# A change to a kernel

A Trainium2 kernel in raw Bass. Each change is traced through the code before it is run; then its result is given, and at the end why.

## The inputs

From the reference program:

~~~python
D_MODEL = 2048
BATCH = 1
SEQ = 256
DEPTH = 1
GRID_W = 64
CTX_LEN = 256
EPS = 1e-6
M_HEADS = 8
M_HEAD_DIM = 128
M_WIDTH = M_HEADS * M_HEAD_DIM
M_CHUNK = 128
CONV_K = 5
F_BIAS_LO = 3.0
F_BIAS_HI = 6.0
A_HEADS = 8
A_HALF_DIM = 64
A_V_DIM = 2 * A_HALF_DIM
A_WIDTH = A_HEADS * A_V_DIM
Q_BLOCK = 128
ROPE_BASE = 10000.0
P_HEADS = 8
N_KEYS = 128
N_EXPERTS = N_KEYS * N_KEYS
P_KEY_DIM = 256
P_TOPK = 16
TOKEN_BLOCK = 128
IN_SIZES = (M_WIDTH, M_WIDTH, M_WIDTH, M_WIDTH, 4 * M_HEADS, A_WIDTH, A_WIDTH, A_WIDTH, D_MODEL, D_MODEL)
P_IN = sum(IN_SIZES)
GATE_OFFSET = 4 * M_WIDTH
DEPTH_2 = 2
GLA_HEADS = 4
GLA_DK = D_MODEL // 16
GLA_DV = D_MODEL // 8
GLA_LOWRANK = 16
GLA_TAU = 16.0
GLA_CHUNK = 64
FOX_HEADS = 8
FOX_DH = D_MODEL // 16
FOX_W = FOX_HEADS * FOX_DH
FOX_BLOCK = 128
S5_WIDTH = D_MODEL
S5_GROUP_CH = 16
S5_GROUPS = S5_WIDTH // S5_GROUP_CH
S5_STATE = 64
N_EVEN = (DEPTH_2 + 1) // 2
N_ODD = DEPTH_2 // 2
AB_IN = sum(AB_SIZES)
def setup_inputs(seed=0):
    out = dict(first_inputs(seed))
    for name, value in second_inputs(seed + 1).items():
        if name != "x":
            out[name + "_2"] = value
    return out
def setup_inputs(seed=0):
    import zlib
    import numpy as np
    out = dict(_drawn_inputs(seed))
    spreads = {}
    factors = {'norm1_w': 8.0,
     'conv_b': 8.0,
     'm_norm_w': 8.0,
     'lambdas': 5.681,
     'a_norm_w': 8.0,
     'norm2_w': 8.0,
     'w_pq': 2.993,
     'expert_u': 3.36,
     'expert_v': 2.983,
     'ab_norm_g_2': 6.401,
     'gla_alpha_b_2': 37.712,
     'gla_head_g_2': 47.542,
     'fox_f_b_2': 5.645,
     'c_norm_g_2': 47.564,
     's5_lambda_re_2': 64.0,
     's5_lambda_im_2': 41.736,
     's5_log_step_2': 44.0,
     's5_b_re_2': 58.272,
     's5_b_im_2': 58.856,
     's5_c_re_2': 58.496,
     's5_c_im_2': 58.936,
     'glu_b_2': 64.0,
     'final_norm_g_2': 31.779}
    for name, (base, spread) in spreads.items():
        noise = np.random.default_rng([zlib.crc32(name.encode()), seed]).standard_normal(out[name].shape)
        drawn = base * np.exp(spread * noise) if base else spread * noise
        out[name] = jnp.asarray(drawn.astype(out[name].dtype))
    for name, factor in factors.items():
        out[name] = (out[name] * factor).astype(out[name].dtype)
    return out
~~~

## The kernel

This version passes the check below. Parts that the changes do not touch are left out, as marked.

~~~python
import itertools
import math
from contextlib import ExitStack, contextmanager
import numpy as np
import concourse.bass as bass
from concourse import mybir
F32 = mybir.dt.float32
U32 = mybir.dt.uint32
F32R = mybir.dt.float32r
ALU = mybir.AluOpType
ACT = mybir.ActivationFunctionType
AX = mybir.AxisListType
P = 128
D = 2048
KT = D // P
T = 256
IT = T // P
# ... lines 18 to 25 left out
        self.before = None
    @contextmanager
    def stage(self):
        stack, mine = ExitStack(), []
        def sem(name):
            mine.append(stack.enter_context(self.nc.semaphore(name)))
            return mine[-1]
        with self.nc.Block() as block:
            if self.before:
                @block.sync
                def _(sp):
                    for s in self.before[1]:
                        sp.sem_clear(s)
            yield block, sem
        if self.before:
            self.before[0].close()
        self.before = (stack, mine)
class Chain:
    def __init__(self, eng, sem):
        self.eng, self.sem, self.n, self.turn = eng, sem, 0, 0
    def __call__(self, ins):
        ins.then_inc(self.sem, 1)
        self.n += 1
        self.eng.wait_ge(self.sem, self.turn + self.n)
# ... lines 50 to 59 left out
def stream_buffers(sb, name, stack, slots=SLOTS):
# ... lines 61 to 148 left out
def stream(st, nc, name, w, segments, buffers, banks, hooks=None, small=()):
# ... lines 150 to 161 left out
        small_in, chain = sem(f"{name}_small_in"), sem(f"{name}_chain")
# ... lines 163 to 170 left out
        def _(sp):
            for dst, src in small:
                sp.dma_start(dst, src).then_inc(small_in, 16)
            for h in range(halves):
                hooks.sp_step(sp, h)
                if h >= slots:
                    sp.wait_ge(split_done, h - slots + 1)
                sp.dma_start(ring[:, h % slots, :], w[h // 2][:, (h % 2) * HALF:(h % 2 + 1) * HALF]).then_inc(unit_in[h % slots], 16)
# ... lines 179 to 207 left out
                                    nc.tensor.matmul(banks[s][:, :].rearrange("p (a t) -> p a t", a=2), fast(weights[0]), fast(seg["both"](k)),
                                                     start=(k == 0), stop=(k == KT - 1), skip_group_check=True)
                                    mm = nc.tensor.matmul(banks[s][:, 0:T], fast(weights[1]), fast(seg["both"](k)[:, 0, :]),
                                                          start=False, stop=(k == KT - 1), skip_group_check=True)
# ... lines 212 to 316 left out
H = 8
# ... lines 318 to 321 left out
        def sb(name, shape):
            return own.enter_context(nc.sbuf_tensor(name, shape, F32))
        squares = sb("mod_squares", [P, KT, 512])
        rows = sb("mod_rows", [P, 2, 512])
# ... lines 326 to 337 left out
        small_in, x_in = sem("mod_small_in"), sem("mod_x_in")
# ... lines 339 to 341 left out
        silu_done, rows_done, turned = sem("mod_silu_done"), sem("mod_rows_done"), sem("mod_turned")
        mean_done, root_done, chain = sem("mod_mean_done"), sem("mod_root_done"), sem("mod_chain")
# ... lines 344 to 393 left out
                    mm = nc.tensor.transpose(banks[2 + g][:, i * P:(i + 1) * P], rows[:, g, i * P:(i + 1) * P], con["ident"])
# ... lines 395 to 434 left out
        self.nc, self.t, self.con, self.rows_in, self.groups, self.base = nc, t, con, con["mod_rows_in"], groups, base
        self.rows, self.acc, self.c_silu, self.found, self.product = rows, acc, c_silu, found, product
# ... lines 437 to 483 left out
        self.nc, self.t, self.sums, self.brow, self.banks, self.con = nc, t, sums, brow, banks, con
        self.q, self.k, self.ones_of_v, self.cols = b["q"], b["k"], b["v"][:, :, :, P:P + 1], cols
        self.given, self.rows = b["gate_rows"], b["gate_rows"][0:8, :].rearrange("p (d t) -> p d t", d=2)
        late = b["z"][:, :, :].rearrange("p i n -> p (i n)")
        self.conv_q, self.conv_k, self.swapped, self.turned = late[:, 0:T], late[:, T:3 * T], late[:, 3 * T:4 * T], late[:, 4 * T:5 * T]
# ... lines 489 to 497 left out
        self.cols_done, self.cols_out, self.chain, self.achain = sem("gate_cols_done"), sem("gate_cols_out"), sem("gate_chain"), sem("gate_act_chain")
# ... lines 499 to 521 left out
            mm = self.nc.tensor.matmul(self.banks[4 + j][0:8, :], self.con["ident"][0:32, 8 * j:8 * j + 8], self.given[:, :], start=True, stop=True)
        mm.then_inc(self.picked, 1)
    def gate_columns(self, pe):
        ident, out = self.con["ident"], self.banks[4]
# ... lines 526 to 574 left out
        nc, sums = self.nc, self.sums
# ... lines 576 to 579 left out
        link = Chain(gp, self.gchain)
# ... lines 581 to 589 left out
        nc, link, banks = self.nc, self.link, self.banks
# ... lines 591 to 622 left out
        nc, link = self.nc, self.link
# ... lines 624 to 643 left out
        self.link = Chain(dve, self.chain)
    def dve_step(self, dve, u):
        sums, v = self.sums, u - self.AT_V
# ... lines 647 to 674 left out
        def sb(name, shape):
            return own.enter_context(nc.sbuf_tensor(name, shape, F32))
        bias = sb("in_bias", [P, 32])
# ... lines 678 to 688 left out
        sums = ModulationSums(nc, t, con, (2, 3), 0, rows, acc, c_silu, modc2, 0, found, product)
# ... lines 690 to 699 left out
        def sb(name, shape):
            return own.enter_context(nc.sbuf_tensor(name, shape, F32))
        mask = sb("ml_mask", [P, 2, 2, T])
        sel = sb("ml_sel", [8, 8, P])
# ... lines 704 to 707 left out
        small_in, scores, bent = sem("ml_small_in"), sem("ml_scores"), sem("ml_masked_done")
        exps, weighted, values, out_done = sem("ml_exps"), sem("ml_weighted"), sem("ml_values"), sem("ml_out_done")
        chain = sem("ml_chain")
# ... lines 711 to 715 left out
        def _(sp):
            sp.dma_start(mask[:, :, :, :], t["c_mmask"]).then_inc(small_in, 16)
            sp.dma_start(sel[:, :, :], t["c_sel"]).then_inc(small_in, 16)
# ... lines 719 to 721 left out
            def score(h):
                if h >= 2:
                    pe.wait_ge(weighted, 4 * (h - 1))
                for j in range(4):
                    nc.tensor.matmul(S(h, j), b["k"][:, h, j * P:(j + 1) * P], b["q"][:, h, :], start=True, stop=True)
                nc.tensor.matmul(G(h)[:, :], sel[:, h, :], g["rows"][:, :, :].rearrange("p d t -> p (d t)"), start=True, stop=True).then_inc(scores, 1)
# ... lines 728 to 795 left out
        def sb(name, shape):
            return own.enter_context(nc.sbuf_tensor(name, shape, F32))
# ... lines 798 to 802 left out
        mx = sb("da_max", [P, 2, 2])
        sums = sb("da_sums", [P, 2, 2])
        pT = sb("da_probs_t", [P, 2, 512])
        small_in, scores, maxed, exps = sem("da_small_in"), sem("da_scores"), sem("da_maxed"), sem("da_exps")
        mixed, turned, turned_out, values, out_done = sem("da_mixed"), sem("da_turned"), sem("da_turned_out"), sem("da_values"), sem("da_out_done")
        lam_sum, lam_exp, chain = sem("da_lam_sum"), sem("da_lam_exp"), sem("da_chain")
        N = H * IT
        scale = 64.0 ** -0.5
        @block.sync
        def _(sp):
            sp.dma_start(lam4[:, :, :], t["lambdas"]).then_inc(small_in, 16)
        @block.tensor
        def _(pe):
            def score(n):
                h, i = divmod(n, IT)
                if n >= 2:
                    pe.wait_ge(exps, 2 * (n - 1))
                for m in range(2):
                    r = slice(64 * m, 64 * m + 64)
                    mm = nc.tensor.matmul(banks[2 * (n % 2) + m][:, :], b["q"][r, 8 + h, i * P:(i + 1) * P], b["k"][r, 8 + h, :], start=True, stop=True)
                mm.then_inc(scores, 1)
            def turn(n):
                pe.wait_ge(mixed, n + 1)
                if n >= 2:
                    pe.wait_ge(turned_out, n - 1)
                for j in range(4):
                    mm = nc.tensor.transpose(banks[4 + n % 2][:, j * P:(j + 1) * P], probs[:, n % 2, 0, j * P:(j + 1) * P], con["ident"])
                mm.then_inc(turned, 1)
            def value(n):
                h, i = divmod(n, IT)
                pe.wait_ge(turned_out, n + 1)
                if n >= 2:
                    pe.wait_ge(out_done, n - 1)
                for j in range(4):
                    mm = nc.tensor.matmul(banks[6 + n % 2][:, 0:P], pT[:, n % 2, j * P:(j + 1) * P], b["v"][:, j, 8 + h, 0:P], start=(j == 0), stop=(j == 3))
                mm.then_inc(values, 1)
# ... lines 839 to 875 left out
            def maxima(n):
                dve.wait_ge(scores, n + 1)
                for m in range(2):
                    link(nc.vector.reduce_max(mx[:, n % 2, m:m + 1], banks[2 * (n % 2) + m][:, :], axis=AX.X))
                nc.vector.tensor_single_scalar(mx[:, n % 2, :], mx[:, n % 2, :], -scale, ALU.mult).then_inc(maxed, 1)
# ... lines 881 to 888 left out
            def keep(n):
                h, i = divmod(n, IT)
                dve.wait_ge(values, n + 1)
                nc.vector.tensor_copy(oa[:, i, h, :], banks[6 + n % 2][:, 0:P]).then_inc(out_done, 1)
# ... lines 893 to 907 left out
            mm = nc.tensor.transpose(banks[first_bank + n % 2][:, j * P:(j + 1) * P], parts[4 * n + j], con["ident"])
# ... lines 909 to 911 left out
        def sb(name, shape):
            return own.enter_context(nc.sbuf_tensor(name, shape, F32))
# ... lines 914 to 917 left out
        small_in, squared, mean_done, root_done = sem("mo_small_in"), sem("mo_squared"), sem("mo_mean_done"), sem("mo_root_done")
        sig_done, d_done, m_done, chain, gchain = sem("mo_sig_done"), sem("mo_d_done"), sem("mo_m_done"), sem("mo_chain"), sem("mo_gchain")
        turned, emptied, inv_done = sem("mo_turned"), sem("mo_emptied"), sem("mo_inv_done")
        src = (hm, oa)
        @block.sync
        def _(sp):
            sp.dma_start(wm[:, :], t["m_norm_w"]).then_inc(small_in, 16)
            sp.dma_start(wa[:, :], t["a_norm_w"]).then_inc(small_in, 16)
        @block.scalar
        def _(act):
            for s in range(2):
                nc.scalar.activation(sq[:, s, :, :], src[s][:, :, :, :].rearrange("p i h d -> p (i h) d"), ACT.Square).then_inc(squared, 1)
            nc.scalar.activation(z[:, :, :], z[:, :, :], ACT.Sigmoid).then_inc(sig_done, 1)
            act.wait_ge(mean_done, 1)
            nc.scalar.activation(ms[:, :, :], ms[:, :, :], ACT.Sqrt).then_inc(root_done, 1)
            for n in range(8):
                act.wait_ge(turned, n + 1)
                nc.scalar.activation(yT[:, 2 * n:2 * n + 2, :], banks[n % 2][:, :].rearrange("p (f t) -> p f t", f=2), ACT.Copy).then_inc(emptied, 1)
# ... lines 936 to 953 left out
        def _(gp):
            link = Chain(gp, gchain)
            gp.wait_ge(small_in, 32)
            link(nc.gpsimd.tensor_single_scalar(wa[:, :], wa[:, :], 1.0 - LAM_INIT, ALU.mult))
            gp.wait_ge(inv_done, 1)
            flat = oa[:, :, :, :].rearrange("p i h d -> p (i h) d")
            link(nc.gpsimd.tensor_tensor(flat, flat, ms[:, 1, :].unsqueeze(2).broadcast_to([P, IT * H, P]), ALU.mult))
            nc.gpsimd.tensor_tensor(flat, flat, wa[:, :].unsqueeze(1).broadcast_to([P, IT * H, P]), ALU.mult).then_inc(d_done, 1)
        @block.tensor
        def _(pe):
            parts = [src[s][:, i, f, :] for s in range(2) for f in range(H) for i in range(IT)]
            def ready(pe, n):
                if n == 0:
                    pe.wait_ge(m_done, 1)
                if n == 4:
                    pe.wait_ge(d_done, 1)
            turn_to_columns(pe, nc, banks, 0, parts, con, ready, turned, emptied)
class RowNorm:
    def __init__(self, nc, name, bank, src, dst, gain, con, root, squares, gain_of=None, shift=None):
        self.nc, self.name, self.bank, self.src, self.dst, self.gain = nc, name, bank, src, dst, gain
# ... lines 974 to 976 left out
        self.chain, self.scaled, self.shifted = sem(f"{self.name}_chain"), sem(f"{self.name}_scaled"), sem(f"{self.name}_shifted")
# ... lines 978 to 983 left out
        nc, link = self.nc, Chain(dve, self.chain)
# ... lines 985 to 1021 left out
        nc, link, x2 = self.nc, Chain(dve, self.chain), self.dst
# ... lines 1023 to 1038 left out
        self.link = link
# ... lines 1040 to 1048 left out
        self.nc, self.name, self.src, self.total, self.squares = nc, name, src, total, squares
# ... lines 1050 to 1082 left out
        def _(sp):
            for q in range(4):
                sp.wait_ge(norm.scaled, 4 * q + 4)
                sp.dma_start(out[:, 4 * q:4 * q + 4, :], xT[:, 4 * q:4 * q + 4, :]).then_inc(stored, 16)
            sp.wait_ge(stored, 64)
        @block.scalar
        def _(act):
            norm.act_root(act)
        @block.tensor
        def _(pe):
            norm.pe(pe)
        @block.vector
        def _(dve):
            norm.dve_root(dve)
            for q in range(4):
                norm.dve_scale(dve, q)
            dve.wait_ge(norm.scaled, KT)
E8 = 8
TOPK = 16
NKEYS = 128
class Selection:
    def __init__(self, nc, sb, scores, idxs, gates):
        self.nc, self.scores, self.idxs, self.gates = nc, scores, idxs, gates
# ... lines 1106 to 1110 left out
        self.chain, self.selected = sem(f"{prefix}_chain"), sem(f"{prefix}_selected")
# ... lines 1112 to 1116 left out
        nc, link = self.nc, Chain(dve, self.chain)
# ... lines 1118 to 1134 left out
        sums = cand[:, :, :].rearrange("p a b -> p (a b)")
# ... lines 1136 to 1178 left out
    def score(self, pe):
        pe.wait_ge(self.keys_in, 32)
        pe.wait_ge(self.q_free, RING + 2)
        for tile in range(IT):
            for f in range(2):
                mm = self.nc.tensor.matmul(self.bank[:, (2 * tile + f) * P:(2 * tile + f + 1) * P], self.q[:, f, tile * P:(tile + 1) * P], self.keys[:, f, :],
                                           start=True, stop=True)
        mm.then_inc(self.scored, 1)
# ... lines 1187 to 1201 left out
def peer_experts(st, nc, t, banks, h2, q, keys, vb, h2tm, selection, idxs, gates, con, xT, g2):
# ... lines 1203 to 1206 left out
    def sb(name, shape, dt=F32):
        return own.enter_context(nc.sbuf_tensor(name, shape, dt))
# ... lines 1209 to 1214 left out
    with st.stage() as (block, sem):
# ... lines 1216 to 1236 left out
            def stage(which, n, i, tile):
                gp.sem_inc(passed, 1)
                nc.gpsimd.tensor_copy(staged[which][:, tile, :], idxs[:, tile, bass.ds(i * TOPK, TOPK)]).then_inc(staged_done, 1)
                gp.wait_ge(staged_done, n)
# ... lines 1241 to 1326 left out
        def _(act):
# ... lines 1328 to 1357 left out
            for k, e in enumerate(by_pe):
                act.wait_ge(v_used, LAST + k - 3)
                nc.scalar.activation(diag[:, k % 4, :], con["ident"], ACT.Copy, scale=wts[:, 1, e:e + 1]).then_inc(diag_done, 1)
                if k == 3:
                    for b in range(4):
                        nc.scalar.activation(ytm[:, 0, b * 512:(b + 1) * 512], banks[b][:, :], ACT.Copy).then_inc(copied, 1)
        @block.tensor
        def _(pe):
# ... lines 1366 to 1377 left out
            def step(n, i, tile):
                for e in range(TOPK):
# ... lines 1380 to 1382 left out
                    for b in range(4):
                        mm = nc.tensor.matmul(banks[4 * tile + b][:, :], diag[:, e % 4, :], vb[:, s, b * 512:(b + 1) * 512], start=False, stop=False,
                                              skip_group_check=True)
# ... lines 1386 to 1390 left out
            def turn(tile, parts, done):
                for b in parts:
                    pe.wait_ge(done, b + 1)
                    for f in range(4 * b, 4 * b + 4):
                        mm = nc.tensor.transpose(banks[4 * tile + b][:, (f % 4) * P:(f % 4 + 1) * P], ytm[:, tile, f * P:(f + 1) * P], con["ident"])
                    mm.then_inc(turned, 1)
            for k, e in enumerate(by_pe):
                row = last_row(pe, e)
                pe.wait_ge(diag_done, LAST + k + 1)
                for b in range(4):
                    mm = nc.tensor.matmul(banks[4 + b][:, :], diag[:, k % 4, :], row[:, b * 512:(b + 1) * 512], start=False, stop=False,
                                          skip_group_check=True)
# ... lines 1403 to 1407 left out
G = 4
SUB = 16
NB = T // SUB
class SplitAndLogs(SplitFirst):
# ... lines 1412 to 1418 left out
    def bind(self, sem, segments):
        super().bind(sem, segments)
        self.narrow_done, self.narrow_out, self.ups, self.sized, self.sizes = sem("gl_narrow_done"), sem("gl_narrow_out"), sem("gl_ups"), sem("gl_sized"), sem("gl_sizes")
        self.achain, self.chain = sem("gl_achain"), sem("gl_chain")
# ... lines 1423 to 1439 left out
    def act_step(self, act, u):
        nc, x, mag, fx = self.nc, self.x, self.mag, self.fx
        _, _, alpha_b, forget_b = self.small
        if u == self.second:
            self.alink = Chain(act, self.achain)
            act.wait_ge(self.narrow_done, 1)
            nc.scalar.activation(self.low[:, :], self.banks[4][0:16, 0:T], ACT.Copy).then_inc(self.narrow_out, 1)
            nc.scalar.activation(fx[:, 0, :], self.banks[4][32:40, 0:T], ACT.Identity, bias=forget_b[:, 0:1]).then_inc(self.narrow_out, 1)
# ... lines 1448 to 1458 left out
        if u == self.first + 4:
            nc.scalar.activation(mag[:, :, :], mag[:, :, :], ACT.Ln, bias=1.0).then_inc(self.sizes, 1)
            nc.scalar.activation(fx[:, 1, :], fx[:, 1, :], ACT.Ln, bias=1.0).then_inc(self.sizes, 1)
    def dve_step(self, dve, u):
        nc, x, mag, fx, la, fr, ones = self.nc, self.x, self.mag, self.fx, self.la, self.fr, self.ones
# ... lines 1464 to 1472 left out
        if u == self.first + 6:
            for n in range(4):
                self.link(nc.vector.tensor_tensor_scan(la[:, n, :], ones[:, :], x[:, n, :], 0.0, ALU.mult, ALU.add))
        if u == self.first + 7:
            self.link(nc.vector.tensor_single_scalar(fx[:, 0, :], fx[:, 0, :], 0.0, ALU.min))
# ... lines 1478 to 1484 stand in the diff
        place = sb("ga_place", [P, SUB, P])
        diag_mask = sb("ga_diag_mask", [P, P])
        dq = sb("ga_dq", [P, G, T])
        qd = sb("ga_qd", [P, G, T])
        kd = sb("ga_kd", [P, 3, G, T])
        pair = sb("ga_pair", [P, 3, G * NB, SUB])
        at = sb("ga_at", [P, 2, G, T])
        small_in, dq_in, dq_out, q_done = sem("ga_small_in"), sem("ga_dq_in"), sem("ga_dq_out"), sem("ga_q_done")
        kexp, kdone, kused = sem("ga_kexp"), sem("ga_kdone"), sem("ga_kused")
        diff, pexp, pdone, pused = sem("ga_diff"), sem("ga_pexp"), sem("ga_pdone"), sem("ga_pused")
# ... lines 1495 to 1506 stand in the diff
                j = m - 1
                act.wait_ge(diff, j + 1)
                nc.scalar.activation(pair[:, j % 3, :, j:SUB], pair[:, j % 3, :, j:SUB], ACT.Exp).then_inc(pexp, 1)
                if m >= 4:
                    act.wait_ge(kused, m - 3)
# ... lines 1512 to 1519 stand in the diff
            d4 = dq[:, :, :].rearrange("p g (m s) -> p g m s", s=SUB)
            nc.gpsimd.tensor_copy(d4[:, :, 0, :], gp_la[:, :, 0, :]).then_inc(dq_in, 1)
            for h in range(G):
                ins = nc.gpsimd.tensor_tensor(d4[:, h, 1:, :], gp_la[:, h, 1:, :], gp_la[:, h, 0:NB - 1, SUB - 1:SUB].broadcast_to([P, NB - 1, SUB]), ALU.subtract)
# ... lines 1524 to 1528 left out
            for m in range(1, NB):
                gp.wait_ge(kexp, G * m)
                nc.gpsimd.tensor_tensor(kd[:, m % 3, :, 0:SUB * m], kd[:, m % 3, :, 0:SUB * m], k[:, :, 0:SUB * m], ALU.mult).then_inc(kdone, 1)
        @block.vector
        def _(dve):
# ... lines 1534 to 1536 left out
            def difference(j):
                if j >= 3:
                    dve.wait_ge(pused, j - 2)
                n = SUB - j
                nc.vector.tensor_tensor(pair[:, j % 3, :, j:SUB], b3[:, :, j:SUB], b3[:, :, j:j + 1].broadcast_to([P, G * NB, n]), ALU.subtract).then_inc(diff, 1)
            def products(j):
                n = SUB - j
# ... lines 1544 to 1557 stand in the diff
                for g2 in range(2):
                    heads = banks[g2][:, :].rearrange("p (g t) -> p g t", g=2)
                    own_half = slice(jt * P, (jt + 1) * P)
                    link(nc.vector.tensor_tensor(at[:, jt, 2 * g2:2 * g2 + 2, own_half], heads[:, :, own_half],
                                                 diag_mask[:, :].unsqueeze(1).broadcast_to([P, 2, P]), ALU.mult))
            dve.wait_ge(kused, NB - 1)
            for jt in range(2):
                for g2 in range(2):
                    between = banks[2 + 2 * jt + g2][:, :].rearrange("p (g t) -> p g t", g=2)
                    own_half = slice(jt * P, (jt + 1) * P)
                    dst = at[:, jt, 2 * g2:2 * g2 + 2, own_half]
                    link(nc.vector.tensor_tensor(dst, dst, between[:, :, own_half], ALU.add))
                    if jt == 0:
                        link(nc.vector.tensor_copy(at[:, 0, 2 * g2:2 * g2 + 2, P:T], between[:, :, P:T]))
            dve.sem_inc(at_done, 1)
# ... lines 1573 to 1582 stand in the diff
            for j in range(SUB):
                pe.wait_ge(pdone, j + 1)
                for g2 in range(2):
                    out = banks[g2][:, :].rearrange("p (m s) -> p m s", s=SUB)[:, :, j:SUB]
                    mm = nc.tensor.matmul(out, place[:, j, :], pair[:, j % 3, g2 * 2 * NB:(g2 + 1) * 2 * NB, j:SUB], start=(j == 0), stop=(j == SUB - 1),
                                          skip_group_check=True)
                mm.then_inc(pused, 1)
                m = j + 1
                if m < NB:
                    pe.wait_ge(kdone, m)
                    for h in range(G):
                        cols = slice((h % 2) * T + SUB * m, (h % 2) * T + SUB * (m + 1))
                        n = min(P, SUB * m)
                        mm = nc.tensor.matmul(banks[2 + h // 2][0:n, cols], kd[:, m % 3, h, 0:n], qd[:, h, SUB * m:SUB * (m + 1)], start=True, stop=True)
                        if SUB * m > P:
# ... lines 1598 to 1716 stand in the diff
            return own.enter_context(nc.sbuf_tensor(name, shape, F32))
        wg = sb("ao_w", [P, 1024])
        sq = sb("ao_sq", [P, IT * G, 256])
        ms = sb("ao_ms", [P, IT * G])
        small_in, squared, mean_done, root_done = sem("ao_small_in"), sem("ao_squared"), sem("ao_mean_done"), sem("ao_root_done")
        g_done, f_done, chain, turned, emptied = sem("ao_g_done"), sem("ao_f_done"), sem("ao_chain"), sem("ao_turned"), sem("ao_emptied")
# ... lines 1723 to 1726 left out
        def _(sp):
            sp.dma_start(wg[:, :], t["head_g"]).then_inc(small_in, 16)
        @block.scalar
        def _(act):
            nc.scalar.activation(sq[:, :, :], o3, ACT.Square).then_inc(squared, 1)
            act.wait_ge(mean_done, 1)
            nc.scalar.activation(ms[:, :], ms[:, :], ACT.Sqrt).then_inc(root_done, 1)
            for n in range(8):
                act.wait_ge(turned, n + 1)
                nc.scalar.activation(mixed[:, 2 * n:2 * n + 2, :], banks[n % 2][:, :].rearrange("p (f t) -> p f t", f=2), ACT.Copy).then_inc(emptied, 1)
        @block.gpsimd
        def _(gp):
            nc.gpsimd.tensor_tensor(frows, frows, gates[:, :, 1024:2048], ALU.mult).then_inc(f_done, 1)
# ... lines 1740 to 1752 left out
        def _(pe):
            parts = [src[:, i, f * P:(f + 1) * P] for src in (rows, frows) for f in range(8) for i in range(IT)]
            def ready(pe, n):
                if n == 0:
                    pe.wait_ge(g_done, 1)
                if n == 4:
                    pe.wait_ge(f_done, 1)
            turn_to_columns(pe, nc, banks, 0, parts, con, ready, turned, emptied)
# ... lines 1761 to 1765 left out
def layer_ab(st, nc, t, banks, con, xT, tables):
    with ExitStack() as own:
        def sb(name, shape, stack=own):
            return stack.enter_context(nc.sbuf_tensor(name, shape, F32))
# ... lines 1770 to 1772 left out
        qk = sb("ab_qk", [P, 24, T], heads)
        v = sb("ab_v", [P, IT, 2048], heads)
        gates = sb("ab_gates", [P, IT, 2048], heads)
        la = sb("ab_log_sums", [P, G, T], heads)
        fr = sb("ab_forget_rows", [8, 2, T], heads)
        with ExitStack() as s2:
# ... lines 1779 to 1781 left out
            stream(st, nc, "ab", t["w_ab"], [
                dict(kind="fm", n=4, cols=512, on="vector", both=lambda k: both[:, :, k, :], **ends(nc, qk)),
                dict(kind="fm", n=20, cols=512, on="vector", both=lambda k: both[:, :, k, :], **ends(nc, qk[:, 4:24, :])),
                dict(kind="tm", n=4, tiles=2, lhs=lambda s, k, i: parts[s][:, k, i * P:(i + 1) * P],
                     evac=lambda act, c, tile, psum: nc.scalar.activation(v[:, tile, bass.ds(c * 512, 512)], psum, ACT.Copy)),
                dict(kind="tm", n=4, tiles=2, lhs=lambda s, k, i: parts[s][:, k, i * P:(i + 1) * P],
                     evac=lambda act, c, tile, psum: nc.scalar.activation(gates[:, tile, bass.ds(c * 512, 512)], psum, ACT.Silu)),
            ], stream_buffers(sb, "ab", s2), banks, SplitAndLogs(nc, "ab", h3, *parts, norm, banks, small, la, fr, gates, lambda name, shape: sb(name, shape, s2)),
# ... lines 1790 to 1797 stand in the diff
        out = (both_out[:, 0], both_out[:, 1])
        stream(st, nc, "ab_out", t["w_ab_out"], [dict(kind="fm", n=16, cols=512, on="vector", both=lambda k: both_out[:, :, k, :], evac=add_to(nc, xT))],
               stream_buffers(sb, "ab_out", own), banks,
               SplitAndStep(nc, t, "ab_out", h3, *out, tables, sb, RunningSquares(nc, "n4", xT, con["row_total"], sb("n4_squares", [P, 4, T]))))
PAIRS = 64
STEP = 4
NQ = 4
QP = PAIRS // NQ
# ... lines 1806 to 1811 left out
class SplitAndStep(SplitFirst):
# ... lines 1813 to 1824 left out
    def bind(self, sem, segments):
        super().bind(sem, segments)
        self.row_squares.bind(sem, segments[0]["free"])
        self.small_in, self.chain, self.step_done, self.arg_done = sem("sp_small_in"), sem("sp_chain"), sem("sp_step"), sem("sp_arg")
        self.mag_done, self.trig_done, self.inverse, self.gp_chain = sem("sp_mag"), sem("sp_trig"), sem("sp_inverse"), sem("sp_gp_chain")
    def sp_step(self, sp, h):
        if h == 3:
            for dst, src in ((self.lr, "s5_lr"), (self.li, "s5_li"), (self.ls, "s5_ls")):
                sp.dma_start(dst[:, :], self.t[src]).then_inc(self.small_in, 16)
    def act_step(self, act, u):
        self.row_squares.act_step(act, u)
        nc = self.nc
        if u == 1:
            act.wait_ge(self.small_in, 48)
            nc.scalar.activation(self.ls[:, :], self.ls[:, :], ACT.Exp).then_inc(self.step_done, 1)
        if u == 3:
            act.wait_ge(self.arg_done, 1)
            nc.scalar.activation(self.mag[:, :], self.mag[:, :], ACT.Exp).then_inc(self.mag_done, 1)
# ... lines 1843 to 1849 left out
    def dve_step(self, dve, u):
# ... lines 1851 to 1868 left out
        if u == 3:
# ... lines 1870 to 1872 left out
            nc.vector.reciprocal(self.den[:, :], self.den[:, :]).then_inc(self.inverse, 1)
    def gp(self, gp):
# ... lines 1875 to 1890 left out
        def times(out, x, real, turned, n):
            wide = lambda y: y.broadcast_to([P, 2, n, PAIRS])
# ... lines 1893 to 1939 left out
class S5Rows:
# ... lines 1941 to 1948 left out
    def product(self, eng, link, q, steps, table, rows, out, op):
        C = self.C
        p1, p2 = self.b1[:, :, 0:steps, :], self.b2[:, :, 0:steps, :]
        for n0 in range(0, QP, QP // 2):
            here, pairs = slice(n0, n0 + QP // 2), slice(q * QP + n0, q * QP + n0 + QP // 2)
# ... lines 1954 to 1969 left out
        def sb(name, shape):
            return own.enter_context(nc.sbuf_tensor("ss_" + name, shape, F32))
# ... lines 1972 to 2006 left out
        def _(gp):
            nc.gpsimd.memset(rows.h[1][:, :, :, :, :], 0.0).then_inc(cleared, 1)
# ... lines 2009 to 2192 left out
class SplitAndPrepare(SplitAndSmooth):
# ... lines 2194 to 2205 left out
    def act_step(self, act, u):
        if 4 <= u < 20:
# ... lines 2208 to 2211 left out
            for s in range(2):
                self.nc.scalar.activation(*self.steps_of(q, r, s), ACT.Copy).then_inc(self.stacked_act, 1)
# ... lines 2214 to 2233 left out
class GluChain(SplitFirst):
# ... lines 2235 to 2239 left out
    def bind(self, sem, segments):
        self.gated, self.scaled, self.split = sem("glu_gated"), sem("glu_scaled"), sem("glu_split")
# ... lines 2242 to 2254 left out
    def dve_step(self, dve, u):
        if u < KT:
            dve.wait_ge(self.opened, u + 1)
            dve.wait_ge(self.gated, u + 1)
            self.nc.vector.tensor_tensor(self.sig[:, u, :], self.sig[:, u, :], self.ug[:, KT + u, :], ALU.mult).then_inc(self.scaled, 1)
            dve.wait_ge(self.scaled, u + 1)
# ... lines 2261 to 2265 left out
def layer_c(st, nc, t, banks, con, xT, tables):
    with ExitStack() as own:
        def sb(name, shape, stack=own):
            return stack.enter_context(nc.sbuf_tensor(name, shape, F32))
# ... lines 2270 to 2293 left out
def layout_second(i):
# ... lines 2295 to 2310 left out
    pairs = lambda a: a.reshape(PAIRS, P).T
# ... lines 2312 to 2324 left out
    o["c_diag_mask"] = ((r[:, None] // SUB == r[None] // SUB) & (r[None] % SUB >= r[:, None] % SUB)).astype(f)
    q = np.arange(T).reshape(IT, P).T
    o["c_causal"] = np.where(np.arange(T)[None, None] <= q[:, :, None], 0.0, NEG).astype(f)
# ... lines 2328 to 2334 stand in the diff
    ones = ctx.enter_context(nc.sbuf_tensor("ones", [P, P], F32))
    gains = ctx.enter_context(nc.sbuf_tensor("gains", [P, 8, KT], F32))
    with st.stage() as (block, sem):
        const_in = sem("const_in")
        @block.sync
        def _(sp):
            sp.dma_start(ident[:, :], t["c_ident"]).then_inc(const_in, 16)
            sp.dma_start(ones[:, :], t["c_ones"]).then_inc(const_in, 16)
            sp.dma_start(gains[:, 0:6, :], t["gains"]).then_inc(const_in, 16)
            sp.wait_ge(const_in, 48)
# ... lines 2345 to 2416 left out
def first_mixer(st, nc, t, banks, con, xT, modc2, c_silu, row_total):
    with ExitStack() as own:
        def sb(name, shape, stack=own):
            return stack.enter_context(nc.sbuf_tensor(name, shape, F32))
# ... lines 2421 to 2446 left out
        with ExitStack() as s2:
# ... lines 2448 to 2456 left out
            chain = BranchChain(nc, t, yT, y, sums, banks, gsig, sb("merge_sum", [P, T], s2), m, xT,
# ... lines 2458 to 2462 left out
            stream(st, nc, "mix", t["w_mix"], [
# ... lines 2464 to 2467 left out
                buffers, banks, chain, small=[(gb[:, :], t["b_in_gates"]), (modc2[:, 2 * KT:4 * KT], t["b_mod"][:, 4 * KT:6 * KT])])
def peer_block(st, nc, t, banks, con, xT, modc2, row_total):
    with ExitStack() as own:
        def sb(name, shape, stack=own, dt=F32):
            return stack.enter_context(nc.sbuf_tensor(name, shape, dt))
# ... lines 2473 to 2475 left out
        scores = sb("peer_scores", [P, IT, 16, NKEYS])
# ... lines 2477 to 2490 left out
def program(nc, t, out):
    with ExitStack() as ctx:
# ... lines 2493 to 2497 left out
        modc2 = ctx.enter_context(nc.sbuf_tensor("modc2", [P, 64], F32))
        xT = ctx.enter_context(nc.sbuf_tensor("xT", [P, KT, T], F32))
# ... lines 2500 to 2592 left out
~~~

## The check

Each version is built for the chip and then run in the instruction-level simulator with its race detector on. The run must end, and the outputs must be finite and agree with the reference within bounds. A version can fail by a data race, a semaphore race, a deadlock, NaN or inf, wrong values, a read of memory that it has not written, or a refusal by the build. The simulator fills memory that was never written with NaN and refuses most reads of bytes that still belong to an earlier tile.

## Change 1, to the kernel above

~~~diff
--- before.py
+++ after.py
@@ -1478,7 +1478,7 @@
             self.link(nc.vector.tensor_tensor(fx[:, 0, :], fx[:, 0, :], fx[:, 1, :], ALU.subtract))
             self.link(nc.vector.tensor_tensor_scan(fr[:, 0, :], ones[0:8, :], fx[:, 0, :], 0.0, ALU.mult, ALU.add))
             self.link(nc.vector.tensor_single_scalar(fr[:, 1, :], fr[:, 0, :], -1.0, ALU.mult))
-def gla(st, nc, t, banks, qk, v, la, o, con):
+def gla_and_fox(st, nc, t, banks, qk, v, la, o, fr, of, con):
     with ExitStack() as own, st.stage() as (block, sem):
         def sb(name, shape):
             return own.enter_context(nc.sbuf_tensor(name, shape, F32))
@@ -1495,12 +1495,38 @@
         chain, gchain, at_done, values, inner = sem("ga_chain"), sem("ga_gchain"), sem("ga_at_done"), sem("ga_values"), sem("ga_inner")
         zeroed = sem("ga_zeroed")
         q, k = qk[:, 0:4, :], qk[:, 4:8, :]
+        mask = sb("fx_mask", [P, IT, T])
+        pairs = sb("fx_pair", [40, 8, T])
+        rows = sb("fx_rows", [40, T])
+        minus = sb("fx_minus", [40, T])
+        s = sb("fx_scores", [P, 2, T])
+        mx = sb("fx_max", [P, 2, 2])
+        sums = sb("fx_sums", [P, 2])
+        pT = sb("fx_pt", [P, 2, T])
+        fx_in, scores, maxed, exps, normed = sem("fx_small_in"), sem("fx_scores_done"), sem("fx_maxed"), sem("fx_exps"), sem("fx_normed")
+        turned, turned_out, fx_values, out_done, rows_done, fx_chain = sem("fx_turned"), sem("fx_turned_out"), sem("fx_values"), sem("fx_out_done"), sem("fx_rows_done"), sem("fx_chain")
+        scale = float(P) ** -0.5
+        N = H * IT
+        wide = lambda n: (n % IT + 1) * P
+        score_of = lambda n: banks[6][:, (n % 2) * T:(n % 2) * T + wide(n)]
+        turn_of = lambda n: banks[7][:, 0:wide(n)]
+        value_of = lambda n: banks[7][:, T + (n % 2) * P:T + (n % 2 + 1) * P]
         @block.sync
         def _(sp):
             for dst, src in ((place[:, :, :], "c_place"), (diag_mask[:, :], "c_diag_mask")):
                 sp.dma_start(dst, t[src]).then_inc(small_in, 16)
+            for dst, src in ((pairs[:, :, :], "c_sel_pair"), (rows[:, :], "c_row_pair"), (mask[:, :, :], "c_causal")):
+                sp.dma_start(dst, t[src]).then_inc(fx_in, 16)
         @block.scalar
         def _(act):
+            def exponential(n):
+                act.wait_ge(maxed, n + 1)
+                nc.scalar.activation(s[:, n % 2, 0:wide(n)], s[:, n % 2, 0:wide(n)], ACT.Exp, bias=mx[:, n % 2, 1:2], accum_out=sums[:, n % 2:n % 2 + 1]).then_inc(exps, 1)
+            def put_turned(n):
+                act.wait_ge(turned, n + 1)
+                if n >= 2:
+                    act.wait_ge(fx_values, n - 1)
+                nc.scalar.activation(pT[:, n % 2, 0:wide(n)], turn_of(n), ACT.Copy).then_inc(turned_out, 1)
             act.wait_ge(dq_in, 2)
             nc.scalar.activation(dq[:, :, :], dq[:, :, :], ACT.Exp).then_inc(dq_out, 1)
             for m in range(1, NB):
@@ -1512,8 +1538,14 @@
                 for h in range(G):
                     ins = nc.scalar.activation(kd[:, m % 3, h, 0:SUB * m], la[:, h, 0:SUB * m], ACT.Exp, scale=-1.0, bias=la[:, h, SUB * m - 1:SUB * m])
                     ins.then_inc(kexp, 1)
+                exponential(j)
+                if j >= 1:
+                    put_turned(j - 1)
             act.wait_ge(diff, SUB)
             nc.scalar.activation(pair[:, (SUB - 1) % 3, :, SUB - 1:SUB], pair[:, (SUB - 1) % 3, :, SUB - 1:SUB], ACT.Exp).then_inc(pexp, 1)
+            exponential(N - 1)
+            put_turned(N - 2)
+            put_turned(N - 1)
         @block.gpsimd
         def _(gp):
             gp_la = la[:, :, :].rearrange("p g (m s) -> p g m s", s=SUB)
@@ -1544,14 +1576,44 @@
                 dve.wait_ge(pexp, j + 1)
                 link(nc.vector.tensor_tensor(pair[:, j % 3, :, j:SUB], pair[:, j % 3, :, j:SUB], q3[:, :, j:SUB], ALU.mult))
                 nc.vector.tensor_tensor(pair[:, j % 3, :, j:SUB], pair[:, j % 3, :, j:SUB], k3[:, :, j:j + 1].broadcast_to([P, G * NB, n]), ALU.mult).then_inc(pdone, 1)
+            fx_link = Chain(dve, fx_chain)
+            def maxima(n):
+                i, w = n % IT, wide(n)
+                dve.wait_ge(scores, n + 1)
+                if n >= 2:
+                    dve.wait_ge(turned, n - 1)
+                fx_link(nc.vector.scalar_tensor_tensor(out=s[:, n % 2, 0:w], in0=score_of(n), scalar=scale, in1=mask[:, i, 0:w], op0=ALU.mult, op1=ALU.add))
+                fx_link(nc.vector.reduce_max(mx[:, n % 2, 0:1], s[:, n % 2, 0:w], axis=AX.X))
+                nc.vector.tensor_single_scalar(mx[:, n % 2, 1:2], mx[:, n % 2, 0:1], -1.0, ALU.mult).then_inc(maxed, 1)
+            def normalise(n):
+                w = wide(n)
+                dve.wait_ge(exps, n + 1)
+                fx_link(nc.vector.reciprocal(sums[:, n % 2:n % 2 + 1], sums[:, n % 2:n % 2 + 1]))
+                nc.vector.tensor_scalar(s[:, n % 2, 0:w], s[:, n % 2, 0:w], sums[:, n % 2:n % 2 + 1], None, ALU.mult).then_inc(normed, 1)
+            def keep(n):
+                h, i = divmod(n, IT)
+                dve.wait_ge(fx_values, n + 1)
+                nc.vector.tensor_copy(of[:, i, h, :], value_of(n)).then_inc(out_done, 1)
             for n in range(4):
                 nc.vector.memset(banks[2 + n][:, :], 0.0).then_inc(zeroed, 1)
             difference(0)
             difference(1)
+            dve.wait_ge(fx_in, 48)
+            nc.vector.tensor_single_scalar(rows[0:8, :], fr[:, 0, :], 1.0 / scale, ALU.mult).then_inc(rows_done, 1)
+            fx_link(nc.vector.tensor_single_scalar(minus[32:40, :], fr[:, 1, :], 1.0 / scale, ALU.mult))
+            nc.vector.tensor_tensor(pairs[32:40, :, :], pairs[32:40, :, :], minus[32:40, :].unsqueeze(1).broadcast_to([8, 8, T]), ALU.mult).then_inc(rows_done, 1)
+            maxima(0)
             for j in range(SUB):
                 products(j)
                 if j + 2 < SUB:
                     difference(j + 2)
+                normalise(j)
+                if j + 1 < N:
+                    maxima(j + 1)
+                if j >= 2:
+                    keep(j - 2)
+            keep(N - 2)
+            keep(N - 1)
             dve.wait_ge(small_in, 32)
             dve.wait_ge(pused, SUB)
             for jt in range(2):
@@ -1573,10 +1635,36 @@
             for i in range(IT):
                 for g2 in range(2):
                     dve.wait_ge(values, 2 * i + g2 + 1)
-                    link(nc.vector.tensor_single_scalar(o[:, i, 2 * g2:2 * g2 + 2, :], banks[6 + g2][:, :].rearrange("p (g d) -> p g d", g=2), float(P) ** -0.5, ALU.mult))
+                    link(nc.vector.tensor_single_scalar(o[:, i, 2 * g2:2 * g2 + 2, :], banks[g2][:, :].rearrange("p (g d) -> p g d", g=2), float(P) ** -0.5, ALU.mult))
                 dve.sem_inc(inner, 1)
         @block.tensor
         def _(pe):
+            def score(n):
+                h, i = divmod(n, IT)
+                w = wide(n)
+                if n >= 2:
+                    pe.wait_ge(maxed, n - 1)
+                nc.tensor.matmul(score_of(n), qk[:, 8 + h, i * P:(i + 1) * P], qk[:, 16 + h, 0:w], start=True, stop=False, skip_group_check=True)
+                nc.tensor.matmul(score_of(n), rows[:, i * P:(i + 1) * P], pairs[:, h, 0:w], start=False, stop=True, skip_group_check=True).then_inc(scores, 1)
+            def turn(n):
+                pe.wait_ge(normed, n + 1)
+                if n >= 1:
+                    pe.wait_ge(turned_out, n)
+                for j in range(n % IT + 1):
+                    mm = nc.tensor.transpose(turn_of(n)[:, j * P:(j + 1) * P], s[:, n % 2, j * P:(j + 1) * P], con["ident"])
+                mm.then_inc(turned, 1)
+            def value(n):
+                h, i = divmod(n, IT)
+                pe.wait_ge(turned_out, n + 1)
+                if n >= 2:
+                    pe.wait_ge(out_done, n - 1)
+                for j in range(i + 1):
+                    mm = nc.tensor.matmul(value_of(n), pT[:, n % 2, j * P:(j + 1) * P], v[:, j, 1024 + h * P:1024 + (h + 1) * P], start=(j == 0), stop=(j == i), skip_group_check=True)
+                mm.then_inc(fx_values, 1)
+            pe.wait_ge(fx_in, 48)
+            pe.wait_ge(rows_done, 2)
+            score(0)
+            score(1)
             pe.wait_ge(small_in, 32)
             pe.wait_ge(q_done, 1)
             pe.wait_ge(zeroed, 4)
@@ -1598,119 +1686,22 @@
                             n = SUB * m - P
                             mm = nc.tensor.matmul(banks[4 + h // 2][0:n, cols], kd[:, m % 3, h, P:P + n], qd[:, h, SUB * m:SUB * (m + 1)], start=True, stop=True)
                     mm.then_inc(kused, 1)
+                if j >= 1:
+                    value(j - 1)
+                turn(j)
+                if j + 2 < N:
+                    score(j + 2)
+            value(N - 1)
             pe.wait_ge(at_done, 1)
             for i in range(IT):
                 if i:
                     pe.wait_ge(inner, i)
                 for h in range(G):
-                    out = banks[6 + h // 2][:, (h % 2) * 256:(h % 2 + 1) * 256]
+                    out = banks[h // 2][:, (h % 2) * 256:(h % 2 + 1) * 256]
                     for jt in range(i + 1):
                         mm = nc.tensor.matmul(out, at[:, jt, h, i * P:(i + 1) * P], v[:, jt, h * 256:(h + 1) * 256], start=(jt == 0), stop=(jt == i))
                     if h % 2:
                         mm.then_inc(values, 1)
-def fox(st, nc, t, banks, qk, v, fr, o, con):
-    with ExitStack() as own, st.stage() as (block, sem):
-        def sb(name, shape):
-            return own.enter_context(nc.sbuf_tensor(name, shape, F32))
-        mask = sb("fx_mask", [P, IT, T])
-        sel = sb("fx_sel", [8, 8, P])
-        selw = sb("fx_sel_wide", [8, 8, T])
-        scaled = sb("fx_rows", [8, 2, T])
-        s = sb("fx_scores", [P, 2, T])
-        mx = sb("fx_max", [P, 2, 2])
-        sums = sb("fx_sums", [P, 2])
-        pT = sb("fx_pt", [P, 2, T])
-        small_in, scores, maxed, exps, normed = sem("fx_small_in"), sem("fx_scores_done"), sem("fx_maxed"), sem("fx_exps"), sem("fx_normed")
-        turned, turned_out, values, out_done, rows_done, chain = sem("fx_turned"), sem("fx_turned_out"), sem("fx_values"), sem("fx_out_done"), sem("fx_rows_done"), sem("fx_chain")
-        scale = float(P) ** -0.5
-        N = H * IT
-        @block.sync
-        def _(sp):
-            for dst, src in ((mask[:, :, :], "c_causal"), (sel[:, :, :], "c_sel"), (selw[:, :, :], "c_sel_wide")):
-                sp.dma_start(dst, t[src]).then_inc(small_in, 16)
-        @block.tensor
-        def _(pe):
-            pe.wait_ge(small_in, 48)
-            pe.wait_ge(rows_done, 1)
-            def score(n):
-                h, i = divmod(n, IT)
-                w = (i + 1) * P
-                out = banks[n % 2][:, 0:w]
-                if n >= 2:
-                    pe.wait_ge(maxed, n - 1)
-                nc.tensor.matmul(out, qk[:, 8 + h, i * P:(i + 1) * P], qk[:, 16 + h, 0:w], start=True, stop=False)
-                nc.tensor.matmul(out, scaled[:, 0, i * P:(i + 1) * P], selw[:, h, 0:w], start=False, stop=False)
-                nc.tensor.matmul(out, sel[:, h, :], scaled[:, 1, 0:w], start=False, stop=True).then_inc(scores, 1)
-            def turn(n):
-                i = n % IT
-                pe.wait_ge(normed, n + 1)
-                if n >= 2:
-                    pe.wait_ge(turned_out, n - 1)
-                for j in range(i + 1):
-                    mm = nc.tensor.transpose(banks[2 + n % 2][:, j * P:(j + 1) * P], s[:, n % 2, j * P:(j + 1) * P], con["ident"])
-                mm.then_inc(turned, 1)
-            def value(n):
-                h, i = divmod(n, IT)
-                pe.wait_ge(turned_out, n + 1)
-                if n >= 2:
-                    pe.wait_ge(out_done, n - 1)
-                for j in range(i + 1):
-                    mm = nc.tensor.matmul(banks[4 + n % 2][:, 0:P], pT[:, n % 2, j * P:(j + 1) * P], v[:, j, h * P:(h + 1) * P], start=(j == 0), stop=(j == i))
-                mm.then_inc(values, 1)
-            score(0)
-            score(1)
-            for n in range(N):
-                turn(n)
-                if n + 2 < N:
-                    score(n + 2)
-                if n >= 1:
-                    value(n - 1)
-            value(N - 1)
-        @block.scalar
-        def _(act):
-            for n in range(N + 1):
-                if n < N:
-                    w = (n % IT + 1) * P
-                    act.wait_ge(maxed, n + 1)
-                    nc.scalar.activation(s[:, n % 2, 0:w], s[:, n % 2, 0:w], ACT.Exp, bias=mx[:, n % 2, 1:2], accum_out=sums[:, n % 2:n % 2 + 1]).then_inc(exps, 1)
-                if n >= 1:
-                    w = ((n - 1) % IT + 1) * P
-                    act.wait_ge(turned, n)
-                    if n >= 3:
-                        act.wait_ge(values, n - 2)
-                    nc.scalar.activation(pT[:, (n - 1) % 2, 0:w], banks[2 + (n - 1) % 2][:, 0:w], ACT.Copy).then_inc(turned_out, 1)
-        @block.vector
-        def _(dve):
-            link = Chain(dve, chain)
-            dve.wait_ge(small_in, 48)
-            nc.vector.tensor_single_scalar(scaled[:, :, :], fr[:, :, :], 1.0 / scale, ALU.mult).then_inc(rows_done, 1)
-            def maxima(n):
-                i = n % IT
-                w = (i + 1) * P
-                dve.wait_ge(scores, n + 1)
-                if n >= 2:
-                    dve.wait_ge(turned, n - 1)
-                link(nc.vector.scalar_tensor_tensor(out=s[:, n % 2, 0:w], in0=banks[n % 2][:, 0:w], scalar=scale, in1=mask[:, i, 0:w], op0=ALU.mult, op1=ALU.add))
-                link(nc.vector.reduce_max(mx[:, n % 2, 0:1], s[:, n % 2, 0:w], axis=AX.X))
-                nc.vector.tensor_single_scalar(mx[:, n % 2, 1:2], mx[:, n % 2, 0:1], -1.0, ALU.mult).then_inc(maxed, 1)
-            def normalise(n):
-                w = (n % IT + 1) * P
-                dve.wait_ge(exps, n + 1)
-                link(nc.vector.reciprocal(sums[:, n % 2:n % 2 + 1], sums[:, n % 2:n % 2 + 1]))
-                nc.vector.tensor_scalar(s[:, n % 2, 0:w], s[:, n % 2, 0:w], sums[:, n % 2:n % 2 + 1], None, ALU.mult).then_inc(normed, 1)
-            def keep(n):
-                h, i = divmod(n, IT)
-                dve.wait_ge(values, n + 1)
-                nc.vector.tensor_copy(o[:, i, h, :], banks[4 + n % 2][:, 0:P]).then_inc(out_done, 1)
-            maxima(0)
-            for n in range(N):
-                if n + 1 < N:
-                    maxima(n + 1)
-                normalise(n)
-                if n >= 2:
-                    keep(n - 2)
-            keep(N - 2)
-            keep(N - 1)
 def ab_heads_out(st, nc, t, banks, og, of, gates, mixed, con):
     with ExitStack() as own, st.stage() as (block, sem):
         def sb(name, shape):
@@ -1790,8 +1781,7 @@
                 small=[(small[0][:, :, :], t["w_narrow"]), (small[1][:, :, :], t["alpha_up"]), (small[2][:, :], t["alpha_b"]), (small[3][:, :], t["forget_b"])])
         og = sb("ab_og", [P, IT, G, 256], heads)
         of = sb("ab_of", [P, IT, H, P], heads)
-        gla(st, nc, t, banks, qk, v, la, og, con)
-        fox(st, nc, t, banks, qk, v[:, :, 1024:2048], fr, of, con)
+        gla_and_fox(st, nc, t, banks, qk, v, la, og, fr, of, con)
         ab_heads_out(st, nc, t, banks, og, of, gates, h3, con)
         heads.close()
         both_out = sb("ab_heads_parts", [P, 2, KT, T])
@@ -2328,7 +2318,12 @@
     wide = np.zeros((8, 8, T), f)
     for h in range(8):
         wide[h, h] = 1.0
-    o["c_sel_wide"] = wide
+    pair = np.zeros((40, 8, T), f)
+    ones_below = np.zeros((40, T), f)
+    ones_below[32:40] = 1.0
+    for h in range(8):
+        pair[h, h] = pair[32 + h, h] = 1.0
+    o["c_sel_pair"], o["c_row_pair"] = pair, ones_below
     return o
 def consts(nc, st, ctx, t):
     ident = ctx.enter_context(nc.sbuf_tensor("ident", [P, P], F32))
~~~

### Trace

1. Hunks in order.
   - `gla` becomes `gla_and_fox`, taking `fr` and `of`.
   - New tiles: `mask` [128,2,256], `pairs` [40,8,256], `rows` and `minus` [40,256], `s`, `mx`, `sums`, `pT`. There are twelve new semaphores. `score_of` is a half of bank 6, `turn_of` is the lower half of bank 7, and `value_of` is a quarter of bank 7's upper half.
   - SP gains three DMAs on `fx_in`.
   - ACT gains `exponential` and `put_turned` inside the m loop and after it.
   - DVE gains `maxima`, `normalise`, `keep` and the row preparation. The GLA output is read from `banks[g2]` instead of `banks[6 + g2]`.
   - PE gains `score`, `turn` and `value`. The GLA output moves to `banks[h // 2]`.
   - `fox` is removed, the caller is changed, and `c_sel_wide` gives way to `c_sel_pair` and `c_row_pair`.

2. Are the new operands initialised? `rows` and `pairs` arrive whole by DMA, 40 partitions each, zeros in 8 to 31. DVE waits `fx_in` 48 before it overwrites `rows[0:8]` and `pairs[32:40]`. `minus` is written only in [32:40], and only [32:40] is read. PE waits `fx_in` 48 and `rows_done` 2. The K=40 product gives, for head h, `fr[h,0,q]/scale * 1 + 1 * fr[h,1,k]/scale`, with zeros times zeros between. That is the sum of the two removed selector matmuls. No NaN enters.

3. Are the preparation operands legal? `pairs[32:40]` and `minus[32:40]` both start in the quadrant at 32, so the Trainium skill's warning in "VectorE: DVE Perf Modes" about two SBUF inputs in different quadrants does not apply. The `minus` write takes one input at partition 0 and writes at 32. `fx_link` waits for it before the multiply reads it. `rows_done` is incremented only by DVE, and PE waits for the full 2.

4. Does the interleaving deadlock? First trip, j=0:
   - DVE passes `rows_done` 2, and PE runs `score(0)` and `score(1)`. `maxima(0)` sets `maxed` 1.
   - ACT runs pair exponent 0, four `kd` exponents, then `exponential(0)`.
   - DVE runs `products(0)`, `difference(2)`, `normalise(0)`, then `maxima(1)` with `scores` 2.
   - PE needs `pdone` 1, `kdone` 1 and `normed` 1, then `turn(0)`, then `score(2)` on `maxed` 1.

   Middle trip, j=7: `maxima(8)` needs `scores` 9 and `turned` 7, both from PE trip 6. `keep(5)` needs `fx_values` 6, also from PE trip 6 through `value(5)`. ACT's `put_turned(6)` needs `turned` 7 and `fx_values` 5. PE's `value(6)` needs `turned_out` 7 and `out_done` 5, which is `keep(4)` on DVE trip 6. All point backwards.

   Last trip, j=15: ACT has left its loop after `exponential(14)` and `put_turned(13)`. `exponential(15)` needs `maxed` 16, from `maxima(15)` on DVE trip 14. `put_turned(14)` gives `turned_out` 15, which `value(14)` needs. `turn(15)` then gives `turned` 16 for `put_turned(15)`, and `value(15)` and `keep(15)` follow. No cycle, and N = SUB = 16 makes the trips match.

5. Are slots reused safely by bytes? `score(n)` waits `maxed` n-1, so `maxima(n-2)` has read that half. `maxima(n)` waits `turned` n-1 before it rewrites `s` and `mx`. The accumulated `sums` of n comes after `maxed` n+1, which follows `normalise(n-2)` on DVE. `put_turned(n)` waits `fx_values` n-1. `value(n)` waits `out_done` n-1. `turn(n)` waits `turned_out` n because there is only one turn slot. Byte for byte every reuse has its wait.

6. Do accumulation bits break when groups share a bank? `score(n)` issues its starting and non-starting matmul back to back, and `value(n)` issues its one or two consecutively. No other start falls in bank 6 or 7 between them, since PE matmuls run in program order. A start clears bits and not data, so the sibling half's finished numbers stay. Values survive this.

7. Does the GLA output in banks 0 and 1 collide? PE waits `at_done` 1, which DVE raises after linked reads of banks 0 to 5. Trip i=1 waits `inner` 1, after both `banks[g2]` reads. Bank 0 is read on `values` 1 while PE writes bank 1 for heads 2 and 3. That closes it, with different banks.

8. Is sharing bank 6 safe between engines? The removed code put score n in `banks[n % 2]`; the new lambda puts both parities in `banks[6]`, bytes 0 to 1023 and 1024 to 2047 of one 2 KiB bank on all 128 partitions. PE issues `score(0)` then `score(1)`, with no wait for n < 2. DVE's `maxima(0)` starts on `scores` 1, which `score(0)` raises, and reads `in0=score_of(0)`. No line orders that read with `score(1)` writing columns 256 to 511 of the same bank and quadrants.

9. Does a later wait separate the pair in bank 6? `score(2)` waits `maxed` 1, so `maxima(0)` is over. `maxima(1)` starts on `scores` 2, already met, and may read columns 256 to 511 while `score(2)` writes columns 0 to 127. In general `score(n)` is held by `maxima(n-2)` and never by `maxima(n-1)`. The Trainium skill's page "PSUM — Partial Sum Buffer" says a TensorE write and a VectorE read in one bank × quadrant collide even at disjoint columns, and that PSUM is to be guarded by bank × quadrant.

10. Bank 7, ACT against PE: after `turn(n)` PE's next bank 7 work is `value(n)`, which waits `turned_out` n+1, so ACT's read is over. That pair closes. DVE against PE: `keep(j-2)` runs after `normalise(j)` has released `turn(j)`. `value(j-1)` is held only by `out_done` j-2, that is `keep(j-3)`. At j=2, `keep(0)` reads columns 256 to 383 while `value(1)` or `turn(2)` may write the bank. This pair is also unordered.

11. Remaining places. The new tiles add 2+8+1+1+2+2 KiB and a few bytes per partition; the total cannot be formed from the printed lines. `value` reads `v` from column 1024, matching the slice the old caller passed. No printed use of `c_sel_wide` remains.

12. Weighing: waits by bytes, values and deadlock all close. What stays open is two engines in one PSUM bank: bank 6 from `score(1)` against `maxima(0)` and bank 7 from `keep` against `value`, `turn` and `put_turned`. Bank 6 is met first, with no wait between the two instructions on any schedule. The remaining doubt is whether the detector judges PSUM by bank or by bytes. The forecast is a PSUM bank conflict counted as a data race.

Verdict before the run: it fails with a data race (chance of passing: 32 in 100).

### Result

The version failed with a data race.

~~~text
PsumBankConflict: PSUM bank conflict (core 0): DVE READ(bank6) and the earlier PE WRITE(bank6) both use PSUM bank 6, partitions 0-31, and nothing orders them: the earlier instruction is PE instruction #8314 and engine DVE is only synchronized with PE instructions through #8313.
Prior Instruction I-13507 :  PE Matmult out=[dt.float32@bank6_set+256:[[512, 128], [1, 256]]] in=[dt.float32@ab_qk_set+4096:[[6144, 128], [1, 256]], dt.float32@ab_qk_set+2176:[[6144, 128], [1, 128]]] start_tensor_calc=True stop_tensor_calc=False tile_size=(128, 128) tile_position=(0, 0) 
Current Instruction I-13167 : DVE TensorScalarPtr wait:S[fx_scores_done]>=1 out=[dt.float32@fx_scores_set:[[512, 128], [1, 128]]] in=[dt.float32@bank6_set:[[512, 128], [1, 128]], 0.08838834764831845, dt.float32@fx_mask_set:[[512, 128], [1, 128]]] op0=AluOpType.mult reverse0=False op1=AluOpType.add reverse1=False apply_transpose=False is_tensor_scalar_addr=False is_scalar_tensor_tensor=True is_tensor_tensor_scan=False negate_second_output=False  update:S[fx_chain]++1
~~~

## Trying a fix

Step 8 found it: `maxima(0)` reads `bank6` on `fx_scores_done` 1 while PE #8314, `score(1)`, writes at +256; DVE knows PE only through #8313. A repair must order whole banks: scores behind `maxima(n-1)`, and bank 7's `turn(n)` behind `keep(n-1)`, moved earlier to avoid deadlock (step 10).

~~~diff
--- before.py
+++ after.py
@@ -1609,9 +1609,8 @@
                     difference(j + 2)
                 normalise(j)
+                if j >= 1:
+                    keep(j - 1)
                 if j + 1 < N:
                     maxima(j + 1)
-                if j >= 2:
-                    keep(j - 2)
-            keep(N - 2)
             keep(N - 1)
             dve.wait_ge(small_in, 32)
@@ -1643,6 +1642,6 @@
                 h, i = divmod(n, IT)
                 w = wide(n)
-                if n >= 2:
-                    pe.wait_ge(maxed, n - 1)
+                if n >= 1:
+                    pe.wait_ge(maxed, n)
                 nc.tensor.matmul(score_of(n), qk[:, 8 + h, i * P:(i + 1) * P], qk[:, 16 + h, 0:w], start=True, stop=False, skip_group_check=True)
                 nc.tensor.matmul(score_of(n), rows[:, i * P:(i + 1) * P], pairs[:, h, 0:w], start=False, stop=True, skip_group_check=True).then_inc(scores, 1)
@@ -1651,4 +1650,5 @@
                 if n >= 1:
                     pe.wait_ge(turned_out, n)
+                    pe.wait_ge(out_done, n)
                 for j in range(n % IT + 1):
                     mm = nc.tensor.transpose(turn_of(n)[:, j * P:(j + 1) * P], s[:, n % 2, j * P:(j + 1) * P], con["ident"])
~~~

Bank 6 now alternates `score(n)`, `maxima(n)`; bank 7 runs `turn(n)`, `put_turned(n)`, `value(n)`, `keep(n)`, each behind the last. The new risk is deadlock. In trip j, `keep(j - 1)` needs `value(j - 1)`, which precedes `turn(j)` and needs `put_turned(j - 1)`, fed by `maxima(j)` and `turn(j - 1)` of the trip before. `score(j + 2)` follows `maxima(j + 1)`. No cycle appears; a fault in left-out lines is the remaining doubt. Chance of passing: 87 in 100.

The patched version passed the check.

The pass confirms the bank order and that moving `keep` brings no deadlock in the simulator; it was not run on a chip. The patch cures the fault and keeps the merge. It gives up `score(n)` overlapping `maxima(n-1)`, and `value(n)` or `turn(n+1)` overlapping `keep(n-1)`. The bank 7 hunks are not proven alone. The old `turned_out` n in `turn` was already implied by the wait in `value(n-1)`, and `out_done` n-1 in `value` is now implied by the wait in `turn`; both are harmless. The code shows no other place to mend.

## Why change 1 failed

The waits guard columns. The rule is that two engines must be ordered per PSUM bank and quadrant; the PSUM page of the Trainium skill states it. Before the change, score n stood in `banks[n % 2]`, so PE wrote one bank while DVE read the other, and the guard of `maxed` n-1 was enough.

A chip would be harmed where the accesses overlap: the skill page measured `PSUM_COLLISION`, status 1004 and wrong reads for a TensorE write against a VectorE read, even at disjoint columns. This kernel on a chip: not run.

The trace in hindsight. Step 8 decided it.

False in step 1: "twelve new semaphores"; the two `sem` lines create five and six, eleven. Also false: "`value_of` is a quarter of bank 7's upper half"; it is 128 of that half's 256 columns, one half of it. Steps 1 and 8 also overstate the even slots: `wide(n)` is 128 for even n, so `score_of` and `turn_of` then cover bytes 0 to 511 of their banks, a quarter and not a half; the verdict does not rest on it.

The message settles the doubt in step 12: the detector judges by bank, since the two accesses share no column.

Step 10's bank 7 fault was not reported. In the patched version it is gone: `turn(n)` waits `out_done` n, so `keep(n-1)` has read before PE writes bank 7 again, and `keep(j - 1)` stands after `normalise(j)` and before `maxima(j + 1)`. Had `keep(j - 2)` stayed behind `maxima(j + 1)`, the new wait would have closed a cycle: `maxima(3)` needs `turn(1)`, `turn(1)` would need `keep(0)`, and `keep(0)` would stand behind `maxima(3)`.

To carry over. When a change packs two alternating slots from separate PSUM banks into one bank, recheck every wait by bank: a wait that is enough for disjoint columns can leave a PE write unordered with another engine's read of the other slot.
